# A change to a kernel

A Trainium2 kernel in raw Bass. Each change is traced through the code before it is run; then its result is given, and at the end why.

## The inputs

From the reference program:

~~~python
D_MODEL = 1024
BATCH = 1
SEQ = 2048
DEPTH = 2
GRID_W = 64
CTX_LEN = 256
N_EVEN = (DEPTH + 1) // 2
N_ODD = DEPTH // 2
MLA_HEADS = 8
MLA_Q_LORA = 256
MLA_KV_LORA = 128
MLA_NOPE = 64
MLA_ROPE = 32
MLA_V = 64
MLA_WIDTH = MLA_HEADS * MLA_V
ML_HEADS = 4
ML_WIDTH = D_MODEL // 2
ML_HEAD_DIM = ML_WIDTH // ML_HEADS
ML_CONV = 3
ML_CHUNK = 128
AB_IN = MLA_Q_LORA + MLA_KV_LORA + MLA_ROPE + MLA_WIDTH + 2 * ML_WIDTH
AB_MIX = MLA_WIDTH + ML_WIDTH
NA_HEADS = 8
NA_HEAD_DIM = 64
NA_WIDTH = NA_HEADS * NA_HEAD_DIM
WIN_R = 8
WIN_C = 16
GQA_HEADS = 8
GQA_KV_HEADS = 2
GQA_HEAD_DIM = 64
GQA_WIDTH = GQA_HEADS * GQA_HEAD_DIM
GQA_KV_WIDTH = GQA_KV_HEADS * GQA_HEAD_DIM
CD_IN = 4 * NA_WIDTH + GQA_WIDTH + 2 * GQA_KV_WIDTH + GQA_WIDTH
CD_MIX = NA_WIDTH + GQA_WIDTH
Q_BLOCK = 128
ROPE_BASE = 10000.0
EPS = 1e-6
kernel_name = 'hybrid_mla_mlstm_natten_gqa_dit'
~~~

The reference program's inputs, by name, type and shape:

~~~text
x: float32 [1, 2048, 1024]
c: float32 [1, 1024]
ctx: float32 [1, 256, 1024]
c_ctx: float32 [1024]
w_mod: float32 [2, 1024, 3072]
b_mod: float32 [2, 3072]
g_norm: float32 [2, 1024]
ab_w_in: float32 [1, 1024, 1952]
ab_w_out: float32 [1, 1024, 1024]
mla_g_q: float32 [1, 256]
mla_w_uq: float32 [1, 256, 768]
mla_g_kv: float32 [1, 128]
mla_w_ukv: float32 [1, 128, 1024]
ml_conv_w: float32 [1, 3, 512]
ml_conv_b: float32 [1, 512]
ml_w_q: float32 [1, 4, 128, 128]
ml_w_k: float32 [1, 4, 128, 128]
ml_w_v: float32 [1, 4, 128, 128]
ml_w_gate: float32 [1, 2, 1536, 8]
ml_b_gate: float32 [1, 2, 8]
ml_g_head: float32 [1, 512]
ml_skip: float32 [1, 512]
cd_w_in: float32 [1, 1024, 3328]
cd_w_out: float32 [1, 1024, 1024]
na_rpb: float32 [1, 8, 15, 31]
gqa_g_q: float32 [1, 64]
gqa_g_k: float32 [1, 64]
g_final: float32 [1024]
~~~

## The kernel

This version passes the check below. Parts that the changes do not touch are left out, as marked.

~~~python
from contextlib import ExitStack
import numpy as np
import concourse.bass as bass
from concourse import mybir
F32 = mybir.dt.float32
BF16 = mybir.dt.bfloat16
F32R = mybir.dt.float32r
ALU = mybir.AluOpType
ACT = mybir.ActivationFunctionType
AX = mybir.AxisListType
P = 128
D = 1024
KD = D // P
SEQ = 2048
CTX = 256
T = SEQ + CTX
CH = 256
NLAT = SEQ // CH
# ... lines 19 to 21 left out
TILES = T // P
HEADS = 8
MLA_Q, MLA_KV, NOPE, ROPE, VD = 256, 128, 64, 32, 64
MLA_D = NOPE + ROPE
ML_HEADS, ML_D, ML_W = 4, 128, 512
AB_IN = MLA_Q + MLA_KV + ROPE + HEADS * VD + 2 * ML_W
NA_W, GQA_W, KV_HEADS = 512, 512, 2
KV_W = KV_HEADS * 64
CD_IN = 4 * NA_W + 2 * GQA_W + 2 * KV_W
# ... lines 31 to 33 left out
class Scope:
    def __init__(self, nc, stack, stage):
        self.nc, self.stack, self.stage, self.sems = nc, stack, stage, []
        stack.callback(self.clear)
    def sb(self, name, shape, dt=F32):
        return self.stack.enter_context(self.nc.sbuf_tensor(f"{self.stage}_{name}", shape, dt))
    def ps(self, name, shape, dt=F32):
        return self.stack.enter_context(self.nc.psum_tensor(f"{self.stage}_{name}", shape, dt))
    def sem(self, name):
        self.sems.append(self.nc.alloc_semaphore(name=f"{self.stage}_{name}"))
        return self.sems[-1]
    def clear(self):
        if self.sems:
            self.nc.clear_and_free_semaphores(self.sems)
            self.nc.all_engine_barrier()
def loop_address(eng, value):
    held = eng.snap(value)
    eng.to_reg(held * 4)
    return held
# ... lines 53 to 57 left out
def reduced(x):
    return x.bitcast(F32R)
def modulation(nc, d):
    with ExitStack() as stack:
# ... lines 62 to 67 left out
        acc = s.ps("acc", [2, 6, 512])
        cond_in, silu_done, bias_in = s.sem("cond_in"), s.sem("silu_done"), s.sem("bias_in")
        w_in = [s.sem(f"w_in{k}") for k in range(4)]
# ... lines 71 to 73 left out
        def _(sp):
# ... lines 75 to 81 left out
            with sp.Fori(0, 2) as l:
                used = [sp.snap(l * KD + k - 3 if k >= 4 else l * (k + 5)) for k in range(KD)]
                for k in range(KD):
                    sp.wait_ge(w_used, used[k])
                    sp.dma_start(w[:, k % 4, :],
                                 d["w_mod"][bass.ds(l, 1), k * P:(k + 1) * P, :].rearrange("a p n -> p (a n)")
                                 ).then_inc(w_in[k % 4], 16)
# ... lines 89 to 93 left out
        def _(pe):
            pe.wait_ge(silu_done, 1)
            with pe.Fori(0, 2) as l:
                for k in range(KD):
                    pe.wait_ge(w_in[k % 4], l * 32 + 16 * (k // 4 + 1))
                    if k == 0:
                        pe.wait_ge(acc_free, l)
                    for n in range(6):
                        mm = nc.tensor.matmul(acc[:, n, :], act[:, k, :], w[:, k % 4, n * 512:(n + 1) * 512],
                                              start=k == 0, stop=k == KD - 1)
                    mm.then_inc(w_used, 1)
        @block.vector
        def _(v):
            v.wait_ge(bias_in, 64)
            for l in range(2):
                v.wait_ge(w_used, KD * (l + 1))
                nc.vector.tensor_tensor(out=out[:, l, :], in0=acc[:].rearrange("c a n -> c (a n)"), in1=bias[:, l, :],
                                        op=ALU.add).then_inc(acc_free, 1)
        @block.gpsimd
        def _(g):
            for l in range(2):
# ... lines 115 to 128 stand in the diff
        half = s.sb("half", [P, 2])
        stage = {"v": s.sb("stage_v", [P, 2, 1024]), "a": s.sb("stage_a", [P, 2, 1024])}
        vec = s.sb("vec", [P, 2, 2, KD])
        gn = s.sb("gn", [P, KD])
        gain = s.sb("gain", [P, NCH, KD])
# ... lines 134 to 140 stand in the diff
        trans_done, trans_free = s.sem("trans_done"), s.sem("trans_free")
        acc_done = {k: s.sem(f"acc_done_{k}") for k in "va"}
        acc_free = {k: s.sem(f"acc_free_{k}") for k in "va"}
        stored = {k: [s.sem(f"stored_{k}{j}") for j in range(2)] for k in "va"}
        groups_of = {False: lat_groups, True: ctx_groups}
        per = {k: sum(g[3] for g in lat_groups if g[0] == k) for k in "va"}
        sets = {k: sum(g[0] == k for g in lat_groups) for k in "va"}
        def numbered(n):
            count, group, found = {"v": 0, "a": 0}, {"v": 0, "a": 0}, []
            for g in groups_of[isinstance(n, int) and n == NLAT]:
                found.append((group[g[0]], count[g[0]], g))
                count[g[0]] += g[3]
                group[g[0]] += 1
            return found
        middle = len(lat_groups) // 2
# ... lines 156 to 162 stand in the diff
            for c in range(2):
                for what in range(2):
# ... lines 165 to 181 stand in the diff
                    sp.wait_ge(acc_free[lane], value)
                    st = stage[lane][:, q % 2, :]
                    if kind == "f":
                        sp.dma_start(dst[:, bass.ds(at, CH)].rearrange("(j p) t -> p j t", p=P),
                                     st[:, 0:count * CH].rearrange("p (j t) -> p j t", t=CH)
                                     ).then_inc(stored[lane][q % 2], 16)
                    else:
                        sp.dma_start(dst[bass.ds(at, CH), :].rearrange("(a p) n -> p a n", p=P),
                                     st[:, 0:2 * cols].rearrange("p (a n) -> p a n", a=2)
                                     ).then_inc(stored[lane][q % 2], 16)
            over_chunks(sp, chunk)
            for k in "va":
                for j in range(2):
                    sp.wait_ge(stored[k][j], 8 * (NLAT * sets[k] + sum(g[0] == k for g in ctx_groups)))
        @block.tensor
        def _(pe):
            pe.sem_inc(acc_free["v"], 2)
            pe.sem_inc(acc_free["a"], 2)
            pe.sem_inc(trans_free, 2)
            def transposes(n, u):
                pe.wait_ge(xn_done, n * 2 + 2)
                for q in range(4):
                    pe.wait_ge(trans_free, n * 4 + q + 1)
                    for kk in range(2):
# ... lines 206 to 212 stand in the diff
                    for i in range(count):
                        pe.wait_ge(acc_free[lane], n * per[lane] + first + i + 1)
# ... lines 215 to 230 stand in the diff
                else:
                    products(n, u, groups[:middle])
                    transposes(n + 1, 1 - u)
# ... lines 234 to 240 stand in the diff
                if of != lane:
                    continue
                eng.wait_ge(stored[lane][q % 2], n * (8 * sets[lane]) + 16 * (q // 2))
                wide = {"f": CH, "t": cols, "tt": 2 * cols}[kind]
                for i in range(count):
                    eng.wait_ge(acc_done[lane], n * per[lane] + first + i + 1)
                    move(stage[lane][:, q % 2, i * wide:(i + 1) * wide], acc[lane][:, (first + i) % 2, 0:wide]
                         ).then_inc(acc_free[lane], 1)
        @block.scalar
        def _(a):
# ... lines 251 to 261 stand in the diff
                groups = numbered(n)
                if isinstance(n, int):
                    leave(a, "a", n, groups, silu)
                else:
                    leave(a, "a", n, groups[:middle], silu)
                    modulate(n + 1, 1 - u)
                    leave(a, "a", n, groups[middle:], silu)
            a.wait_ge(gain_done, NCH)
            a.wait_ge(shift_done, NCH)
            modulate(0, 0)
            over_chunks(a, chunk)
        @block.vector
        def _(v):
# ... lines 275 to 287 stand in the diff
                if isinstance(n, int):
                    leave(v, "v", n, groups, nc.vector.tensor_copy)
# ... lines 290 to 296 stand in the diff
                nc.vector.tensor_scalar(vec[:, 1, c, :], vec[:, 1, c, :], 1.0, None, ALU.add).then_inc(gain_a, 1)
            v.wait_ge(gain_a, 2)
            for n in range(NCH):
                c = n // NLAT
                nc.vector.tensor_tensor(out=gain[:, n, :], in0=vec[:, 1, c, :], in1=gn[:], op=ALU.mult
# ... lines 302 to 327 stand in the diff
        wuq = s.sb("wuq", [P, 2, HEADS * MLA_D])
        wuk, wuv = s.sb("wuk", [P, HEADS * NOPE]), s.sb("wuv", [P, HEADS * VD])
        cos, sin = s.sb("cos", [MLA_D, T]), s.sb("sin", [MLA_D, T])
# ... lines 331 to 347 left out
        acc = s.ps("acc", [P, 2, 512])
# ... lines 349 to 356 left out
        stored = [s.sem(f"stored{u}") for u in range(2)]
        STORES = 5
        block = stack.enter_context(nc.Block())
        @block.sync
        def _(sp):
            def load(n, u):
                at = n * CH
                if not isinstance(n, int):
                    at = sp.snap(at)
                sp.dma_start(c[:, u, :, :], d["p0"][0:384, bass.ds(at, CH)].rearrange("(j p) t -> p j t", p=P)
                             ).then_inc(c_in[u], 16)
                sp.dma_start(kr[:, u, :], d["p0"][384:384 + ROPE, bass.ds(at, CH)]).then_inc(c_in[u], 16)
            def chunk(n, u):
                free, at = n * STORES * 8 + u * STORES * 8, n * CH
                values = [n * 8 + 8, n + 1, n * 14 + 16]
                if not isinstance(n, int):
                    free, at, values = sp.snap(free), loop_address(sp, at), [sp.snap(x) for x in values]
                    sp.wait_ge(stored[1 - u], free)
# ... lines 375 to 401 left out
            for to, name in ((cos, "mla_cos"), (sin, "mla_sin"), (turn, "mla_turn")):
                sp.dma_start(to[:], d[name]).then_inc(const_in, 16)
# ... lines 404 to 475 left out
        def _(v):
# ... lines 477 to 480 left out
            def scale(n, u):
# ... lines 482 to 484 left out
                for j in range(3):
                    nc.vector.scalar_tensor_tensor(out=cn[:, u, j, :], in0=c[:, u, j, :], scalar=g[:, j:j + 1],
                                                   in1=inv[:, u, (j // 2) * CH:(j // 2) * CH + CH], op0=ALU.mult,
                                                   op1=ALU.mult).then_inc(cn_done, 1)
            def chunk(n, u):
                for h in range(HEADS):
                    v.wait_ge(rot_done, n * 8 + h + 1)
                    nc.vector.tensor_tensor(out=qr[:, u, h, :], in0=rot[0:MLA_D, h % 2, 0:CH],
                                            in1=sin[:, bass.ds(n * CH, CH)], op=ALU.mult).then_inc(turned, 1)
                    nc.vector.tensor_tensor(out=qc[:, u, h, :], in0=qs[:, u, h, :], in1=cos[:, bass.ds(n * CH, CH)],
                                            op=ALU.mult).then_inc(kept, 1)
# ... lines 496 to 501 left out
                nc.vector.tensor_tensor(out=krot[:, u, :], in0=rotk[0:ROPE, 0:CH], in1=sink[:, bass.ds(n * CH, CH)],
                                        op=ALU.mult).then_inc(turnedk, 1)
                nc.vector.tensor_tensor(out=kc[:, u, :], in0=kr[:, u, :], in1=cosk[:, bass.ds(n * CH, CH)],
                                        op=ALU.mult).then_inc(keptk, 1)
# ... lines 506 to 526 left out
def attention(nc, d, name, dim, q_src, k_src, v_src, gate_src, mix, with_ctx):
    with ExitStack() as stack:
        s = Scope(nc, stack, name)
# ... lines 530 to 533 left out
        steps = [(c, j) for c, (_, _, keys) in enumerate(q_chunks) for j in keys]
        pieces = [(t, j * 512, min(512, T - j * 512)) for t in range(SEQ // P) for j in range(5)]
        if with_ctx:
            pieces += [(t, SEQ, CTX) for t in range(SEQ // P, TILES)]
        NS, NP, NQ, QT = len(steps), len(pieces), len(q_chunks), heads_q // P
        scale = float(dim) ** -0.5
        NEGS = 2 if with_ctx else 1
# ... lines 541 to 547 stand in the diff
            carried.setdefault(carriers[i * len(carriers) // NP], []).append(i)
        stacked = 2 * dim <= P
        SPLITS = 6
        SKIP = -NS % (RS // 2)
# ... lines 552 to 557 left out
        k_raw, q_raw, v_raw = s.sb("k_raw", [dim, T]), s.sb("q_raw", [dim + 1, heads_q]), s.sb("v_raw", [P, TILES, VD])
# ... lines 559 to 561 left out
        ident = s.sb("ident", [P, P])
        prob = s.sb("prob", [P, RP, 512])
        prob_high, prob_low = s.sb("prob_high", [P, RS, 512]), s.sb("prob_low", [P, RS, 512])
        part = s.sb("part", [P, 2, NP])
        neg = s.sb("neg", [P, 2, QT])
        row = s.sb("row", [QT, 2, P])
        gate = s.sb("gate", [VD, 2, 512])
        inv, share, out = s.sb("inv", [VD, 512]), s.sb("share", [VD, 512]), s.sb("out", [VD, 2, 512])
        first = s.ps("first", [P, 2, 512])
        score = s.ps("score", [P, 2, 512])
        acc = s.ps("acc", [P, 2, 512])
        turned = s.ps("turned", [QT, 512])
        made, ident_in = s.sem("made"), s.sem("ident_in")
        qkv_in = [s.sem(f"qkv_in{u}") for u in range(2)]
        gate_in = [s.sem(f"gate_in{u}") for u in range(2)]
        stored = [s.sem(f"stored{u}") for u in range(2)]
# ... lines 578 to 585 left out
        def over_heads(eng, body):
            body(0, 0, True, True)
            with eng.Fori(0, HEADS // 2 - 1) as i:
                body(i * 2 + 1, 1, False, True)
                body(i * 2 + 2, 0, False, True)
            body(HEADS - 1, 1, False, False)
        block = stack.enter_context(nc.Block())
        @block.sync
        def _(sp):
            def load(h, u, wait):
                if wait is not None:
                    sp.wait_ge(split_done, wait[0])
                    sp.wait_ge(qb_done, wait[1])
                    sp.wait_ge(kb_done, wait[1])
                sp.dma_start(k_raw[:], k_src[bass.ds(h, 1), :, :].rearrange("a r t -> (a r) t")
                             ).then_inc(qkv_in[u], 16)
                sp.dma_start(q_raw[0:dim, :], q_src[bass.ds(h, 1), :, 0:heads_q].rearrange("a r t -> (a r) t")
                             ).then_inc(qkv_in[u], 16)
                sp.dma_start(v_raw[:], v_src[:, bass.ds(h * VD, VD)].rearrange("(j p) n -> p j n", p=P)
                             ).then_inc(qkv_in[u], 16)
            def store(at, u, c, done):
                col, wide, _ = q_chunks[c]
                b = (u * NQ + c) % 2
                sp.wait_ge(out_done, done)
                sp.dma_start(mix[bass.ds(at * VD, VD), col:col + wide], out[:, b, 0:wide]).then_inc(stored[b], 16)
            def head(h, u, is_first, more):
                at = h if isinstance(h, int) else sp.snap(h)
                free = [h * SPLITS + SPLITS, h + 1]
                gated = [h * NQ + c for c in range(NQ)]
                done = [h * NQ + c + 3 for c in range(NQ)]
                turned_at, last = h + 2, h * NQ + 2
                before = h - 1
                if not isinstance(h, int):
                    free = [sp.snap(x) for x in free]
                    turned_at, last, before = sp.snap(turned_at), sp.snap(last), sp.snap(before)
                    gated, done = [sp.snap(x) for x in gated], [sp.snap(x) for x in done]
                if more:
                    load(at + 1, 1 - u, free)
                if not is_first:
                    store(before, 1 - u, NQ - 1, last)
                for c, (col, wide, _) in enumerate(q_chunks):
                    b = (u * NQ + c) % 2
                    sp.wait_ge(out_done, gated[c] + 1)
                    sp.dma_start(gate[:, b, 0:wide], gate_src[bass.ds(at * VD, VD), col:col + wide]).then_inc(gate_in[b], 16)
                    if c == 3 and more:
                        sp.wait_ge(row_done, turned_at)
                        sp.dma_start(q_raw[dim:dim + 1, :].rearrange("a (t n) -> a t n", n=P), row[:, 1 - u, :]
                                     ).then_inc(row_in[1 - u], 16)
                    if c < NQ - 1 or not more:
                        store(at, u, c, done[c])
            sp.dma_start(ident[:], d["ident"]).then_inc(ident_in, 16)
            load(0, 0, None)
            sp.wait_ge(row_done, 1)
            sp.dma_start(q_raw[dim:dim + 1, :].rearrange("a (t n) -> a t n", n=P), row[:, 0, :]).then_inc(row_in[0], 16)
            over_heads(sp, head)
            for b in range(2):
                sp.wait_ge(stored[b], 16 * HEADS * NQ // 2)
        @block.tensor
        def _(pe):
# ... lines 645 to 647 left out
            def find(h, u, i):
                t, col, wide = pieces[i]
                pe.wait_ge(first_free, h * NP + i + 1)
                nc.tensor.matmul(first[:, i % 2, 0:wide], qb[:, t * P:(t + 1) * P], kb[:, col:col + wide],
                                 start=True, stop=True).then_inc(first_done, 1)
            def turn(h, u):
                pe.wait_ge(neg_done, h * NEGS + NEGS)
                pe.wait_ge(row_done, h)
                nc.tensor.transpose(turned[:, 0:P], neg[:, u, :], ident[:]).then_inc(turn_done, 1)
            def scores(h, u, g):
                c, j = steps[g]
                col, wide, _ = q_chunks[c]
# ... lines 660 to 663 left out
                for i, (ks, qs, rows) in enumerate(products):
                    mm = nc.tensor.matmul(score[:, n % 2, 0:wide], reduced(ks[0:rows, u, j * P:(j + 1) * P]),
                                          reduced(qs[0:rows, u, col:col + wide]), start=i == 0, stop=i == len(products) - 1)
                mm.then_inc(score_done, 1)
            def values(h, u, g):
                c, j = steps[g]
                col, wide, keys = q_chunks[c]
# ... lines 671 to 674 left out
                to = acc[:, (u * NQ + c) % 2, 0:wide]
                nc.tensor.matmul(to, reduced(v_high[:, u, j, :]), reduced(prob_high[:, n, 0:wide]),
# ... lines 677 to 701 left out
            pe.wait_ge(ident_in, 16)
# ... lines 703 to 709 left out
        def _(a):
# ... lines 711 to 714 left out
            def again(h, u):
                a.wait_ge(split_done, h * SPLITS + 1)
                nc.scalar.copy(reduced(k_high[dim:2 * dim, u, :]), k_high[0:dim, u, :]).then_inc(again_done, 1)
                a.wait_ge(split_done, h * SPLITS + 4)
                nc.scalar.copy(reduced(q_rest[0:dim, u, :]), q_high[0:dim, u, :]).then_inc(again_done, 1)
            def part_high(h, u, g, is_first):
                wide = q_chunks[steps[g][0]][1]
# ... lines 722 to 725 left out
                nc.scalar.copy(reduced(prob_high[:, slot(u, g), 0:wide]), prob[:, n % RP, 0:wide]).then_inc(high_done, 1)
            def head(h, u, is_first, more):
                a.wait_ge(row_in[u], h * 8 - u * 8 + 16)
                nc.scalar.copy(reduced(q_max[dim:dim + 1, u, :]), q_raw[dim:dim + 1, :]).then_inc(row_set, 1)
# ... lines 730 to 853 left out
        gate = s.sb("gate", [P, 2, D])
        gf = s.sb("gf", [P, D])
        ssq, ms, rstd, half = (s.sb(n, [P, 2, 2]) for n in ("ssq", "ms", "rstd", "half"))
        acc = s.ps("acc", [P, 2, D])
        w_in, gate_in, half_done = s.sem("w_in"), s.sem("gate_in"), s.sem("half_done")
        m_in = [s.sem(f"m_in{u}") for u in range(2)]
        stored = [s.sem(f"stored{u}") for u in range(2)]
# ... lines 861 to 875 left out
            def load(at, u):
                sp.dma_start(m[:, u, :, :], mix[:, bass.ds(at, CH)].rearrange("(k p) t -> p k t", p=P)).then_inc(m_in[u], 16)
                sp.dma_start(x[:, u, :, :], x_src[bass.ds(at, CH), :].rearrange("(a p) n -> p a n", p=P)).then_inc(m_in[u], 16)
# ... lines 879 to 945 left out
def gqa_qkv(nc, d):
    with ExitStack() as stack:
        s = Scope(nc, stack, "gqa")
        NT = 5
# ... lines 950 to 960 left out
        stored = [s.sem(f"stored{u}") for u in range(2)]
# ... lines 962 to 964 left out
        STORES = 7
        LOADS = 3
# ... lines 967 to 969 left out
            def load(at, u):
                q_at = SEQ - CH if isinstance(at, int) and at == SEQ else at
                sp.dma_start(c[:, u, 0:4, :], d["gq"][:, bass.ds(q_at, CH)].rearrange("(j p) t -> p j t", p=P)
                             ).then_inc(c_in[u], 16)
                sp.dma_start(c[:, u, 4, :], d["gk"][:, bass.ds(at, CH)]).then_inc(c_in[u], 16)
                sp.dma_start(vt[:, u, :, :], d["gv"][bass.ds(at, CH), :].rearrange("(a p) n -> p a n", p=P)
                             ).then_inc(c_in[u], 16)
# ... lines 977 to 1067 left out
NA_TILES = WIN_R * GRID_W // P + 1
# ... lines 1069 to 1071 left out
BIAS_W = 128
MASKED = -1e30
def na_window(t):
    last = SEQ // P - NA_TILES
# ... lines 1076 to 1079 left out
def neighbourhood(nc, d):
    with ExitStack() as stack:
        s = Scope(nc, stack, "na")
        NU = SEQ // P
        q, k = s.sb("q", [64, 2, SEQ]), s.sb("k", [64, 2, T])
        v_ = s.sb("v", [P, 2, TILES, P])
        gate, out = s.sb("gate", [64, 2, SEQ]), s.sb("out", [64, 2, SEQ])
        ident, zeros = s.sb("ident", [P, P]), s.sb("zeros", [P, HEADS * 19 * BIAS_W // P])
# ... lines 1088 to 1096 left out
        trans = s.ps("trans", [P, 2, 512])
        acc = s.ps("acc", [P, 2, 512])
        made, zeros_out, table_out, const_in = s.sem("made"), s.sem("zeros_out"), s.sem("table_out"), s.sem("const_in")
        head_in = [s.sem(f"head_in{u}") for u in range(2)]
        stored = [s.sem(f"stored{u}") for u in range(2)]
# ... lines 1102 to 1106 left out
        LOADS = 6
# ... lines 1108 to 1120 left out
            def load(h, u):
                sp.dma_start(k[:, u, :], d["nak"][bass.ds(h * 64, 64), :]).then_inc(head_in[u], 16)
                sp.dma_start(q[:, u, :], d["naq"][bass.ds(h * 64, 64), 0:SEQ]).then_inc(head_in[u], 16)
                sp.dma_start(v_[:, u, :, 0:64], d["nav"][:, bass.ds(h * 64, 64)].rearrange("(j p) n -> p j n", p=P)
                             ).then_inc(head_in[u], 16)
                sp.dma_start(gate[:, u, :], d["gate_na"][bass.ds(h * 64, 64), 0:SEQ]).then_inc(head_in[u], 16)
                table = d["na_table"]
                for b in range(2):
                    source = bass.AP(tensor=table.tensor, offset=table.offset + h * (19 * BIAS_W) + (1 - b) * BIAS_W,
                                     ap=[[1, GRID_W], [BIAS_W, NA_DIFFS], [1, GRID_W]])
                    sp.dma_start(raw[b * GRID_W:(b + 1) * GRID_W, u, :, :], source).then_inc(head_in[u], 16)
# ... lines 1132 to 1286 left out
def mlstm_chunks(nc, d, s, gi, gf):
    H = ML_HEADS
    R = GATE_ROWS
# ... lines 1290 to 1299 left out
    acc = s.ps("acc", [P, 2, 512])
# ... lines 1301 to 1306 left out
    stored = [s.sem(f"stored{u}") for u in range(2)]
# ... lines 1308 to 1441 left out
def mlstm_scans(nc, d, s, gi, gf):
    R = GATE_ROWS
# ... lines 1444 to 1447 left out
    ident = s.sb("ident", [P, P])
    cols = s.sb("cols", [P, 2, TILES, R])
# ... lines 1450 to 1554 left out
def mlstm_recurrence(nc, d):
    with ExitStack() as stack:
        s = Scope(nc, stack, "mlr")
        H, R = ML_HEADS, GATE_ROWS
# ... lines 1559 to 1565 left out
        cols = s.sb("cols", [P, 2 * TILES * R])
# ... lines 1567 to 1572 left out
        stored = [[s.sem(f"stored{dr}{u}") for u in range(2)] for dr in range(2)]
# ... lines 1574 to 1606 left out
            def load(dr, u, tile, start):
                into = loaded[dr][u]
                sp.dma_start(rows[:, dr, u, :], d["ml_rows"][dr, bass.ds(tile, 1), :].rearrange("o n -> (o n)")
                             .partition_broadcast(P)).then_inc(into, 16)
                sp.dma_start(kt[:, dr, u, :], d["lk"][bass.ds(tile, 1)].rearrange("o p n -> (o p) n")).then_inc(into, 16)
                sp.dma_start(qt[:, dr, u, :], d["lq"][bass.ds(tile, 1)].rearrange("o p n -> (o p) n")).then_inc(into, 16)
                sp.dma_start(ktok[:, dr, u, :], d["ltok"][0, bass.ds(start, P), :]).then_inc(into, 16)
                sp.dma_start(vt[:, dr, u, :, 0:P], by_head(d["ltok"][1, bass.ds(start, P), :])).then_inc(into, 16)
            def store(at, done, u):
                for dr in range(2):
                    sp.wait_ge(h_made[dr], done)
                    sp.dma_start(d["hd"][dr, bass.ds(at, 1)].rearrange("o p n -> (o p) n"), hd[:, dr, u, :]
                                 ).then_inc(stored[dr][u], 16)
# ... lines 1620 to 1737 left out
def mlstm_output(nc, d):
    with ExitStack() as stack:
# ... lines 1740 to 1742 left out
        h, centred, square, root, rstd, normed, skipped = (s.sb(n, [P, 2, ML_W]) for n in (
            "h", "centred", "square", "root", "rstd", "normed", "skipped"))
# ... lines 1745 to 1750 left out
        stored = [s.sem(f"stored{u}") for u in range(2)]
# ... lines 1752 to 1772 left out
            def store(n, u):
                at, done = n * CH, n + 3
                if not isinstance(n, int):
                    at, done = loop_address(sp, at), sp.snap(done)
                sp.wait_ge(out_made, done)
                for a in range(2):
                    sp.dma_start(d["mix0"][512:, bass.ds(at, CH)][:, a * P:(a + 1) * P].rearrange("(h p) l -> p h l", p=P),
                                 out[:, u, a, :].rearrange("p (h l) -> p h l", h=H)).then_inc(stored[u], 16)
# ... lines 1781 to 1798 left out
        def _(v):
            def chunk(n, u):
# ... lines 1801 to 1806 left out
                nc.vector.tensor_tensor(out=centred[:], in0=h[:], in1=mu[:], op=ALU.subtract).then_inc(centred_made, 1)
                v.wait_ge(root_made, n + 1)
                nc.vector.reciprocal(rstd[:], root[:]).then_inc(rstd_made, 1)
                v.wait_ge(rstd_made, n + 1)
                v.wait_ge(added, n * H)
                nc.vector.tensor_tensor(out=normed[:], in0=centred[:], in1=rstd[:], op=ALU.mult).then_inc(normed_made, 1)
# ... lines 1813 to 1815 left out
                for k in range(H):
                    head = slice(k * P, (k + 1) * P)
                    nc.vector.scalar_tensor_tensor(out=out[:, u, :, head], in0=normed[:, :, head], scalar=gain[:, k:k + 1],
                                                   in1=skipped[:, :, head], op0=ALU.mult, op1=ALU.add).then_inc(added, 1)
# ... lines 1820 to 1827 left out
        def _(a):
            def chunk(n, u):
                a.wait_ge(loaded[u], n * 48 - u * 48 + 96)
                a.wait_ge(added, n * H)
                for k in range(H):
                    head = slice(k * P, (k + 1) * P)
                    ins = nc.scalar.activation(skipped[:, :, head], xc[:, u, :, head], ACT.Copy, scale=skip[:, k:k + 1])
                ins.then_inc(skip_made, 1)
# ... lines 1836 to 1845 left out
        def _(pe):
            def chunk(n, u):
                for x, total, ready, free, done in ((h, mu, h_made, centred_made, mu_done),
                                                    (square, var, square_made, root_made, var_done)):
                    pe.wait_ge(ready, n + 1)
                    pe.wait_ge(free, n)
                    for a in range(2):
                        mm = nc.tensor.matmul(total[:, a, :], mean[:], x[:, a, :], start=True, stop=True)
                    mm.then_inc(done, 1)
# ... lines 1855 to 1864 left out
def shape_constants():
    def rotary(rows, first, dim):
# ... lines 1867 to 1872 left out
        for base in range(first, rows, dim):
# ... lines 1874 to 1882 left out
    c = {"ident": np.eye(P, dtype=np.float32)}
# ... lines 1884 to 1887 left out
    for t in (0, 1, 2, SEQ // P - 2, SEQ // P - 1):
        first, var = na_window(t)
        assert first - t == NA_OFFSETS[var]
        for b in range(2):
            row = 2 * t + b
            top = min(max(row - WIN_R // 2, 0), ROWS - WIN_R)
            for j in range(NA_TILES):
                for a in range(2):
                    if top <= 2 * (first + j) + a < top + WIN_R:
                        for col in range(GRID_W):
                            left = min(max(col - WIN_C // 2, 0), GRID_W - WIN_C)
                            mask[var, b, col, j, a, left:left + WIN_C] = 0.0
# ... lines 1900 to 1904 left out
def build(nc, ins, out, scratch_kind="Internal", stages=(0, 99)):
    d = dict(ins)
    for name, shape in SCRATCH.items():
        if name not in d:
# ... lines 1909 to 1922 stand in the diff
        lambda: output(nc, d, 1, d["mix1"], d["cd_w_out"][0], d["x1"], out[0], False, True),
    ]
    for step in steps[stages[0]:stages[1]]:
        step()
def kernel(**inputs):
# ... lines 1928 to 1931 left out
    laid["x_all"] = np.concatenate([laid["x"][0], laid["ctx"][0]], axis=0)
# ... lines 1933 to 1935 left out
    arrays, ins = {}, {}
    for name, a in laid.items():
        arrays[f"in_{name}_dram"] = a = np.ascontiguousarray(a)
        ins[name] = nc.dram_tensor(f"in_{name}_dram", a.shape, mybir.dt.from_np(a.dtype), kind="ExternalInput").ap()
    out = nc.dram_tensor("out_0_dram", (1, SEQ, D), F32, kind="ExternalOutput").ap()
    build(nc, ins, out)
    r = run(nc, [arrays], core_ids=[0])
    return r.results[0]["out_0_dram"]
~~~

## The check

Each version is built for the chip and then run in the instruction-level simulator with its race detector on. The run must end, and the outputs must be finite and agree with the reference within bounds. A version can fail by a data race, a semaphore race, a deadlock, NaN or inf, wrong values, a read of memory that it has not written, or a refusal by the build. The simulator fills memory that was never written with NaN and refuses most reads of bytes that still belong to an earlier tile. The race detector takes semaphore waits and drains, with what follows from them, as order. Queue order serves between TensorE's matmuls and transposes, except in the row-tile case below; on another engine it does not order a compute instruction's write after an earlier compute instruction's read, whatever the distance. It also counts as data races, when nothing orders them, two engines on one PSUM bank and 32-partition quadrant, reads included; two matmuls from different row tiles of one tiling mode into one bank and quadrant; and two Pool instructions in which different Q7 cores both read or both write the same 16 partitions, the cores being counted from each operand's start partition. A wait on an engine's compute instruction covers its earlier compute instructions. Most reads of SBUF or PSUM bytes last written under another tensor's name are refused, padding included.

## Change 1, to the kernel above

~~~diff
--- before.py
+++ after.py
@@ -115,14 +115,15 @@
                 g.wait_ge(acc_free, l + 1)
                 g.dma_start(d["mod"][l], out[:, l, :]).then_inc(out_done, 16)
             g.wait_ge(out_done, 32)
-def projection(nc, d, layer, x_src, w_src, width, lat_groups, ctx_groups):
+def projection(nc, d, layer, name, x_src, w_src, w_col, width, lat_groups, ctx_groups):
     with ExitStack() as stack:
-        s = Scope(nc, stack, f"proj{layer}")
-        w = s.sb("w", [P, KD, width])
+        s = Scope(nc, stack, name)
+        w_high, w_low = s.sb("w_high", [P, KD, width]), s.sb("w_low", [P, KD, width])
+        w_raw = s.sb("w_raw", [P, 2, width // 2])
         ident = s.sb("ident", [P, P])
-        x = s.sb("x", [P, 2, 2, D])
-        ht = s.sb("ht", [P, 2, KD, CH])
-        junk = s.sb("junk", [P, 2, D])
+        x = s.sb("x", [P, 2, D])
+        h_high, h_low, h_raw = s.sb("h_high", [P, 2, KD, CH]), s.sb("h_low", [P, 2, KD, CH]), s.sb("h_raw", [P, KD, CH])
+        junk = s.sb("junk", [P, 2, D], BF16)
         ssq = s.sb("ssq", [P, 2, 2])
         ms = s.sb("ms", [P, 2, 2])
         rstd = s.sb("rstd", [P, 2, 2])
@@ -134,7 +135,10 @@
         shift = s.sb("shift", [P, NCH, KD])
         trans = s.ps("trans", [P, 2, 512])
         acc = {"v": s.ps("acc_v", [P, 2, 512]), "a": s.ps("acc_a", [P, 2, 512])}
-        w_in, ident_in, vec_in = s.sem("w_in"), s.sem("ident_in"), s.sem("vec_in")
+        w_high_made, w_split, h_high_made, h_split = (s.sem(n) for n in (
+            "w_high_made", "w_split", "h_high_made", "h_split"))
+        w_in = [s.sem(f"w_in{u}") for u in range(2)]
+        ident_in, vec_in = s.sem("ident_in"), s.sem("vec_in")
         x_in = [s.sem(f"x_in{u}") for u in range(2)]
         gain_a, gain_done, shift_done, half_done = s.sem("gain_a"), s.sem("gain_done"), s.sem("shift_done"), s.sem("half_done")
         ssq_done, ms_done, rstd_done, xn_done = s.sem("ssq_done"), s.sem("ms_done"), s.sem("rstd_done"), s.sem("xn_done")
@@ -156,7 +160,7 @@
         block = stack.enter_context(nc.Block())
         @block.sync
         def _(sp):
-            sp.dma_start(x[:, 0, :, :], x_src[0:CH, :].rearrange("(a p) n -> p a n", p=P)).then_inc(x_in[0], 16)
+            sp.dma_start(x[:], x_src[0:CH, :].rearrange("(a p) n -> p a n", p=P)).then_inc(x_in[0], 16)
             sp.dma_start(ident[:], d["ident"]).then_inc(ident_in, 16)
             sp.dma_start(gn[:], d["g_norm"][layer].rearrange("(k p) -> p k", p=P),
                          allow_slow_non_contiguous=True).then_inc(vec_in, 16)
@@ -165,17 +169,21 @@
                     sp.dma_start(vec[:, what, c, :],
                                  d["mod"][layer, c, what * D:(what + 1) * D].rearrange("(k p) -> p k", p=P),
                                  allow_slow_non_contiguous=True).then_inc(vec_in, 16)
-            for k in range(KD):
-                sp.dma_start(w[:, k, :], w_src[k * P:(k + 1) * P, :]).then_inc(w_in, 16)
+            for i in range(2 * KD):
+                if i > 1:
+                    sp.wait_ge(w_split, i - 1)
+                at = w_col + (i % 2) * (width // 2)
+                sp.dma_start(w_raw[:, i % 2, :], w_src[i // 2 * P:(i // 2 + 1) * P, at:at + width // 2]
+                             ).then_inc(w_in[i % 2], 16)
             def chunk(n, u):
                 last = isinstance(n, int)
                 groups = numbered(n)
                 freed = [n * per[g[0]] + first + g[3] + 2 for _, first, g in groups]
-                used, at = n * 4, n * CH
+                used, at = n * 4 + 4, n * CH
                 if not last:
                     freed, used, at = [sp.snap(f) for f in freed], sp.snap(used), loop_address(sp, at)
                     sp.wait_ge(trans_done, used)
-                    sp.dma_start(x[:, 1 - u, :, :],
+                    sp.dma_start(x[:],
                                  x_src[bass.ds(at + CH, CH), :].rearrange("(a p) n -> p a n", p=P)
                                  ).then_inc(x_in[1 - u], 16)
                 for (q, first, (lane, kind, col, count, cols, dst)), value in zip(groups, freed):
@@ -206,7 +214,7 @@
                         for a in range(2):
                             k = 2 * q + kk
                             mm = nc.tensor.transpose(trans[:, q % 2, kk * CH + a * P:kk * CH + (a + 1) * P],
-                                                     x[:, u, a, k * P:(k + 1) * P], ident[:])
+                                                     x[:, a, k * P:(k + 1) * P], ident[:])
                     mm.then_inc(trans_done, 1)
             def products(n, u, groups):
                 for q, first, (lane, kind, col, count, cols, dst) in groups:
@@ -215,16 +223,20 @@
                         bank = acc[lane][:, (first + i) % 2, :]
                         for a in ([0, 1] if kind == "tt" else [i]):
                             for k in range(KD):
-                                if kind == "f":
-                                    mm = nc.tensor.matmul(bank[:, 0:CH], w[:, k, col + i * P:col + (i + 1) * P],
-                                                          ht[:, u, k, :], start=k == 0, stop=k == KD - 1)
-                                else:
-                                    to = a * cols if kind == "tt" else 0
-                                    mm = nc.tensor.matmul(bank[:, to:to + cols], ht[:, u, k, a * P:(a + 1) * P],
-                                                          w[:, k, col:col + cols], start=k == 0, stop=k == KD - 1)
+                                for j, (w, h) in enumerate(((w_high, h_high), (w_high, h_low), (w_low, h_high))):
+                                    first_of, last_of = k == 0 and j == 0, k == KD - 1 and j == 2
+                                    if kind == "f":
+                                        mm = nc.tensor.matmul(
+                                            bank[:, 0:CH], w[:, k, col + i * P:col + (i + 1) * P].bitcast(F32R),
+                                            h[:, u, k, :].bitcast(F32R), start=first_of, stop=last_of)
+                                    else:
+                                        to = a * cols if kind == "tt" else 0
+                                        mm = nc.tensor.matmul(
+                                            bank[:, to:to + cols], h[:, u, k, a * P:(a + 1) * P].bitcast(F32R),
+                                            w[:, k, col:col + cols].bitcast(F32R), start=first_of, stop=last_of)
                         mm.then_inc(acc_done[lane], 1)
             def chunk(n, u):
-                pe.wait_ge(trans_free, n * 4 + 6)
+                pe.wait_ge(h_split, n + 1)
                 groups = numbered(n)
                 if isinstance(n, int):
                     products(n, u, groups)
@@ -234,7 +246,7 @@
                     products(n, u, groups[middle:])
             pe.wait_ge(ident_in, 16)
             transposes(0, 0)
-            pe.wait_ge(w_in, 16 * KD)
+            pe.wait_ge(w_split, 2 * KD)
             over_chunks(pe, chunk)
         def leave(eng, lane, n, groups, move):
             for q, first, (of, kind, col, count, cols, dst) in groups:
@@ -251,11 +263,12 @@
             def silu(out, in_):
                 return nc.scalar.activation(out, in_, ACT.Silu)
             def modulate(n, u):
+                a.wait_ge(h_split, n)
                 for q in range(4):
                     a.wait_ge(trans_done, n * 4 + q + 1)
                     for kk in range(2):
                         k = 2 * q + kk
-                        ins = nc.scalar.activation(ht[:, u, k, :], trans[:, q % 2, kk * CH:(kk + 1) * CH], ACT.Identity,
+                        ins = nc.scalar.activation(h_raw[:, k, :], trans[:, q % 2, kk * CH:(kk + 1) * CH], ACT.Identity,
                                                    scale=gain[:, bass.ds(n, 1), k], bias=shift[:, bass.ds(n, 1), k])
                     ins.then_inc(trans_free, 1)
             def chunk(n, u):
@@ -275,13 +288,13 @@
             def normalise(n, u):
                 v.wait_ge(x_in[u], (n - u) * 8 + 16)
                 for a in range(2):
-                    nc.vector.tensor_tensor_reduce(junk[:, a, :], x[:, u, a, :], x[:, u, a, :], 1.0, 0.0, ALU.mult,
+                    nc.vector.tensor_tensor_reduce(junk[:, a, :], x[:, a, :], x[:, a, :], 1.0, 0.0, ALU.mult,
                                                    ALU.add, ssq[:, u, a:a + 1]).then_inc(ssq_done, 1)
                 v.wait_ge(ssq_done, n * 2 + 2)
                 nc.vector.tensor_scalar(ms[:, u, :], ssq[:, u, :], 1.0 / D, EPS, ALU.mult, ALU.add).then_inc(ms_done, 1)
                 v.wait_ge(rstd_done, n + 1)
                 for a in range(2):
-                    nc.vector.tensor_scalar(x[:, u, a, :], x[:, u, a, :], rstd[:, u, a:a + 1], None, ALU.mult
+                    nc.vector.tensor_scalar(x[:, a, :], x[:, a, :], rstd[:, u, a:a + 1], None, ALU.mult
                                             ).then_inc(xn_done, 1)
             def chunk(n, u):
                 groups = numbered(n)
@@ -290,7 +303,12 @@
                 else:
                     leave(v, "v", n, groups[:1], nc.vector.tensor_copy)
                     normalise(n + 1, 1 - u)
-                    leave(v, "v", n, groups[1:], nc.vector.tensor_copy)
+                    leave(v, "v", n, groups[1:-1], nc.vector.tensor_copy)
+                    high(n + 1, 1 - u)
+                    leave(v, "v", n, groups[-1:], nc.vector.tensor_copy)
+            def high(n, u):
+                v.wait_ge(trans_free, n * 4 + 6)
+                nc.vector.tensor_copy(reduced(h_high[:, u, :, :]), h_raw[:]).then_inc(h_high_made, 1)
             nc.vector.memset(half[:], -0.5).then_inc(half_done, 1)
             v.wait_ge(vec_in, 80)
             for c in range(2):
@@ -302,26 +320,38 @@
                                         ).then_inc(gain_done, 1)
                 nc.vector.tensor_copy(shift[:, n, :], vec[:, 0, c, :]).then_inc(shift_done, 1)
             normalise(0, 0)
+            high(0, 0)
+            for i in range(2 * KD):
+                half_no = slice(i % 2 * (width // 2), (i % 2 + 1) * (width // 2))
+                v.wait_ge(w_in[i % 2], 16 * (i // 2) + 16)
+                nc.vector.tensor_copy(reduced(w_high[:, i // 2, half_no]), w_raw[:, i % 2, :]).then_inc(w_high_made, 1)
+                v.wait_ge(w_high_made, i + 1)
+                nc.vector.tensor_tensor(out=reduced(w_low[:, i // 2, half_no]), in0=w_raw[:, i % 2, :],
+                                        in1=w_high[:, i // 2, half_no], op=ALU.subtract).then_inc(w_split, 1)
             over_chunks(v, chunk)
         @block.gpsimd
         def _(g):
             def root(n, u):
                 g.wait_ge(ms_done, n + 1)
                 nc.gpsimd.tensor_tensor(out=rstd[:, u, :], in0=ms[:, u, :], in1=half[:], op=ALU.pow).then_inc(rstd_done, 1)
+                g.wait_ge(h_high_made, n + 1)
+                nc.gpsimd.tensor_tensor(out=reduced(h_low[:, u, :, :]), in0=h_raw[:], in1=h_high[:, u, :, :],
+                                        op=ALU.subtract).then_inc(h_split, 1)
             g.wait_ge(half_done, 1)
             over_chunks(g, root)
 def proj0_groups(d):
     o = MLA_Q + MLA_KV + ROPE
     return [("v", "f", 0, 4, P, d["p0"]), ("a", "f", o, 4, P, d["gate0"]),
             ("v", "f", o + 512, 4, P, d["u"]), ("a", "f", o + 1024, 4, P, d["z"])]
-def proj1_groups(d):
+def na_groups(d):
     n = NA_W
-    g0, gk = 4 * n, 4 * n + GQA_W
     nk, nv = ("v", "f", n, 4, P, d["nak"]), ("v", "t", 2 * n, 2, n, d["nav"])
-    gkk, gv = ("v", "f", gk, 1, P, d["gk"]), ("v", "tt", gk + KV_W, 1, KV_W, d["gv"])
-    lat = [("v", "f", 0, 4, P, d["naq"]), nk, ("a", "f", 3 * n, 4, P, d["gate_na"]), ("v", "f", g0, 4, P, d["gq"]),
-           ("a", "f", gk + 2 * KV_W, 4, P, d["gate_gqa"]), nv, gkk, gv]
-    return lat, [nk, nv, gkk, gv]
+    return [("v", "f", 0, 4, P, d["naq"]), nk, nv], [nk, nv]
+def rest_groups(d):
+    g = NA_W
+    gkk, gv = ("v", "f", g + GQA_W, 1, P, d["gk"]), ("v", "tt", g + GQA_W + KV_W, 1, KV_W, d["gv"])
+    return [("a", "f", 0, 4, P, d["gate_na"]), ("v", "f", g, 4, P, d["gq"]),
+            ("a", "f", g + GQA_W + 2 * KV_W, 4, P, d["gate_gqa"]), gkk, gv], [gkk, gv]
 def mla_qkv(nc, d):
     with ExitStack() as stack:
         s = Scope(nc, stack, "mla")
@@ -541,7 +571,7 @@
         LAG, RP, RS = 6, 4, 8
         ends = {sum(len(x[2]) for x in q_chunks[:c + 1]) - 1 + LAG: c for c in range(NQ)}
         TURN = 68
-        PREPARE = 15
+        PREPARE = 13
         carriers = [g for g in range(PREPARE + 1, TURN - 1) if not any(e <= g < e + 3 for e in ends)]
         carried = {}
         for i in range(NP):
@@ -1909,14 +1939,15 @@
             d[name] = nc.dram_tensor("scr_" + name, shape, F32, kind=scratch_kind).ap()
     steps = [
         lambda: modulation(nc, d),
-        lambda: projection(nc, d, 0, d["x_all"], d["ab_w_in"][0], AB_IN, proj0_groups(d), proj0_groups(d)),
+        lambda: projection(nc, d, 0, "proj0", d["x_all"], d["ab_w_in"][0], 0, AB_IN, proj0_groups(d), proj0_groups(d)),
         lambda: mla_qkv(nc, d),
         lambda: attention(nc, d, "mla_att", MLA_D, d["mq"], d["mk"], d["mv"], d["gate0"], d["mix0"], True),
         lambda: mlstm_inputs(nc, d),
         lambda: mlstm_recurrence(nc, d),
         lambda: mlstm_output(nc, d),
         lambda: output(nc, d, 0, d["mix0"], d["ab_w_out"][0], d["x_all"], d["x1"], True, False),
-        lambda: projection(nc, d, 1, d["x1"], d["cd_w_in"][0], CD_IN, *proj1_groups(d)),
+        lambda: projection(nc, d, 1, "proj1", d["x1"], d["cd_w_in"][0], 0, 3 * NA_W, *na_groups(d)),
+        lambda: projection(nc, d, 1, "proj2", d["x1"], d["cd_w_in"][0], 3 * NA_W, CD_IN - 3 * NA_W, *rest_groups(d)),
         lambda: gqa_qkv(nc, d),
         lambda: attention(nc, d, "gqa_att", 64, d["dq"], d["dk"], d["dv"], d["gate_gqa"], d["mix1"][512:], False),
         lambda: neighbourhood(nc, d),
~~~

### Trace

1. The diff, hunk by hunk.
   - `projection` gains `name` and `w_col`; `w` becomes `w_high`, `w_low` and a two-slot `w_raw`; `x` loses its slot dimension; `ht` becomes `h_high`, `h_low` and `h_raw`; `junk` becomes BF16.
   - New semaphores `w_high_made`, `w_split`, `h_high_made`, `h_split` and `w_in[2]`.
   - Sync: x loads go into the single buffer, weights arrive in 16 half rows, and `used` becomes `n * 4 + 4`.
   - Tensor: three F32R products per k, with waits on `h_split` and `w_split`.
   - Scalar: `modulate` writes `h_raw` after `h_split`.
   - Vector: `high`, the weight split, and a different slicing of `leave`.
   - Pool: `h_low`.
   - `proj1_groups` is divided into `na_groups` and `rest_groups`; `PREPARE` goes from 15 to 13; `build` makes three projections.

2. SBUF space, proj0 with width 1952. The two weight tensors take 2 × 62464 = 124928 bytes and `w_raw` 7808. `ident` is 512, `x` 8192, `h_high` and `h_low` 32768, `h_raw` 8192, `junk` 4096, and the two stages 16384. The small ones take 792. The sum is 203672 against about 212992 usable, so it fits. Widths 1536 and 1792 are smaller.

3. Does the single `x` get overwritten while in use? Chunk n+1 is loaded after `trans_done >= 4n+4`. At n=0 that is 4, meaning all four transpose groups of chunk 0. Those waited on `xn_done`, which follows every vector read and write of chunk 0. At n=7 the value is 32, again complete. `x_in[u]` is expected at 16, 16, 32 for n=0, 1, 2, matching one DMA per two chunks. Ordered.

4. `w_raw`: load i waits for `w_split >= i-1`. Load 2 waits for 1, which is the subtract of half row 0, the last reader of slot 0. Load 15 waits for 14, the subtract of row 13. `w_in[i % 2]` is awaited at 16·(i//2)+16, and the next DMA on that semaphore starts only after the earlier one was consumed. The tensor engine waits for 16 = 2·KD splits. Every byte of `w_high` and `w_low` is written under its own name first.

5. `h_raw`: `modulate(n)` waits for `h_split >= n`. The Pool subtract of chunk n-1 waited on `h_high_made`, so both the vector copy and the Pool read are over. `high(n)` waits for `trans_free >= 4n+6`; initial 2 plus 4(n+1) is exactly that. Slot reuse of `h_high` and `h_low` at n+1: the transposes of n+1 follow all products of n-1 on the TensorE queue, which the Trainium skill's TensorE page says completes matmuls in order, and `trans_done` carries this through Scalar to Vector and Pool. Pool operands are all in SBUF. No race appears here.

6. Does the new slicing lock proj0? Groups are v, a, v, a with middle 2. Vector leaves g0, normalises n+1, then leaves g2. PE does g0, g1, the transposes of n+1, then g2. Scalar leaves g1, then modulates n+1 after `h_split >= n+1`, already reached for PE to begin chunk n. `high(n+1)` follows, and nothing it needs stands behind it on Vector. Stores: `sets` is 2 per lane, so each `stored` gets 16 per chunk, and the wait value n·16 matches. The final wait is 8·(16+2)=144, which equals 9 stores × 16. proj0 proceeds.

7. Do the same counts hold for `na_groups`? The lat list is naq, nk, nv, all lane "v". So `sets["v"]` = 3, `per["v"]` = 4+4+2 = 10, and `sets["a"]` = 0. `numbered` starts `group` at zero on every call, so q is 0, 1, 2 in each chunk. Sync increments `stored[lane][q % 2]` by 16: `stored_v0` gets q=0 and q=2, 32 per chunk, while `stored_v1` gets only q=1, 16 per chunk.

8. The consumer is `eng.wait_ge(stored[lane][q % 2], n * (8 * sets[lane]) + 16 * (q // 2))`. Its factor 8·sets = 24 assumes an even split over the two semaphores.
   - n=0: q=0 waits 0, q=1 waits 0, q=2 waits 16 on v0, given by q=0's store. All pass.
   - n=1: q=0 waits 24 on v0, which reaches 32, so it passes. q=1 waits 24 on v1, which holds 16.
   
   Who could raise v1 further? Only the q=1 store of chunk 1. Sync reaches that store after waiting `acc_free["v"]` for freed = 1·10+4+4+2 = 20. That needs the four moves of q=1, which stand behind Vector's wait. The cycle is closed: Vector waits for the store, the store waits for Vector.

9. Could another line feed `stored_v1`? Both store branches in sync carry the same q index, and no other line in the printed `projection` increments it. The old lat list had six "v" groups and two "a" groups, both even, so each semaphore there got 8·sets per chunk. That is what the division removes. `rest_groups` has gq, gkk, gv in lane "v", also three, with the same fault. Sync's closing wait for proj1 would be 8·(24+2) = 208 on v1, whose total can only be 8·16+16 = 144, so even the tail could not be met.

10. Does the v0 wait of 24 matter first? It lies between 16 and 32, halfway through the q=2 DMA's increments. The Trainium skill's DMA page says that only the full 16 means all data landed, so stage slot 0 could be reused before that store has finished reading. That weakness is real on paper. Whether it is reported depends on how the increments are modelled, while the v1 hang comes a group later and needs no timing.

11. Remaining places. `junk` in BF16 is never read, and the sum goes to the F32 `ssq`. The F32R operands are written through `reduced`. `PREPARE = 13` acts through left-out lines in attention, so its effect cannot be settled; proj1 comes later than the first attention. New column bases: `rest_groups` offsets 0, 512, 1024, 1152, 1280 correspond to old 1536, 2048, 2560, 2688, 2816, consistent with `w_col` 1536.

12. Weighing: the forecast is a stop in proj1, at chunk 1, second vector group, on `stored_v1 >= 24` with 16 present. It occurs on every schedule. The partial-DMA wait on `stored_v0` is the lesser alternative, a possible race report beforehand.

Verdict before the run: it deadlocks (chance of passing: 3 in 100).

### Result

The version failed with a semaphore race.

~~~text
SemaphoreRace: DVE (I-30461) waits for semaphore $124 proj1_stored_v0 >= 24, which can be met part-way through SP (I-14618) (incremented it to 32): on hardware the wait may pass before all of it has landed.
~~~

## Trying a fix

Step 10, with step 8's arithmetic, found it: at n=1 DVE awaits 24 on `proj1_stored_v0`, inside the q=2 store's rise from 16 to 32. The factor `8 * sets[lane]` needs counting per semaphore; the closing wait and proj2's three "v" groups need it too.

~~~diff
--- before.py
+++ after.py
@@ -149,5 +149,6 @@
         groups_of = {False: lat_groups, True: ctx_groups}
         per = {k: sum(g[3] for g in lat_groups if g[0] == k) for k in "va"}
-        sets = {k: sum(g[0] == k for g in lat_groups) for k in "va"}
+        def slot_stores(groups, k, j):
+            return (sum(g[0] == k for g in groups) + 1 - j) // 2
         def numbered(n):
             count, group, found = {"v": 0, "a": 0}, {"v": 0, "a": 0}, []
@@ -201,5 +202,6 @@
             for k in "va":
                 for j in range(2):
-                    sp.wait_ge(stored[k][j], 8 * (NLAT * sets[k] + sum(g[0] == k for g in ctx_groups)))
+                    sp.wait_ge(stored[k][j], 16 * (NLAT * slot_stores(lat_groups, k, j)
+                                                   + slot_stores(ctx_groups, k, j)))
         @block.tensor
         def _(pe):
@@ -253,5 +255,5 @@
                 if of != lane:
                     continue
-                eng.wait_ge(stored[lane][q % 2], n * (8 * sets[lane]) + 16 * (q // 2))
+                eng.wait_ge(stored[lane][q % 2], n * (16 * slot_stores(lat_groups, lane, q % 2)) + 16 * (q // 2))
                 wide = {"f": CH, "t": cols, "tt": 2 * cols}[kind]
                 for i in range(count):
~~~

With three groups the waits step by 32 on slot 0 and 16 on slot 1, always whole stores already issued. The closing waits become 272 and 144, the totals sync produces; even lanes keep their old values, and no space is added. Both new group orders trace through without a cycle. What remains is a hidden fault: `PREPARE = 13` in the second attention, whose carrying lines are left out, or the numbers at the end. Chance of passing: 85 in 100.

The patched version passed the check.

The run bears out the count per semaphore and shows no further fault; it does not test proj1's and proj2's waits apart, and the patched version was not run on a chip. The patch cures the fault. It keeps change 1's use of the slots: q=2 and the next chunk's q=0 share slot 0, so Vector must wait for the whole store between them. "always whole stores already issued" is false: at q=2 the same chunk's q=0 store may still be unissued.

## Why change 1 failed

The deciding rule is in the message and in the Trainium skill's DMA page: only a full multiple of 16 shows that a store is complete. The chip is harmed too, because part-way through the rise some engines may still be reading stage slot 0 while Vector overwrites it.

In the passing kernel "v" had 6 or 2 groups per latent chunk and "a" had 2, so 8·sets was a whole number of stores.

The trace in hindsight. Steps 7 and 8 found the cause, but step 8 cleared the wait of 24 on v0 with "which reaches 32, so it passes". That tests only whether the value is reached, not whether it falls at a store boundary.

Step 10 cited the full-16 rule, yet left the report as something that "depends on how the increments are modelled". The message shows that the check counts such a wait as a semaphore race. Vector's q=0 wait also stands before the q=1 wait that hangs. Step 12 therefore ranked the two faults in the wrong order.

The second fault, `stored_v1` waited at 24 with 16 available, follows from the printed arithmetic but was not run to. The patched version does not have it: its q=1 wait at n=1 is 16 on v1, which chunk 0 supplies.

To carry over. When a list of DMA stores is divided so that a lane's count per chunk turns odd, recompute every wait on its alternating semaphores: each must be a multiple of 16 and equal the total up to the slot's last store. A threshold between multiples is itself the fault, even if the value is later reached.
